# A change to a kernel

A Trainium2 kernel in raw Bass. Each change is traced through the code before it is run; then its result is given, and at the end why.

## The inputs

From the reference program:

~~~python
D_MODEL = 1024
BATCH = 1
SEQ = 256
DEPTH = 2
CHUNK = 64
MIX_WIDTH = D_MODEL
N_MIXERS = 4
GROUP_WIDTH = MIX_WIDTH // N_MIXERS
POOL_WINDOWS = (2, 4, 8, 16)
POOL_GROUP = GROUP_WIDTH // len(POOL_WINDOWS)
SGU_HEADS = 4
SGU_BLOCK = 128
SGU_HEAD_DIM = GROUP_WIDTH // SGU_HEADS
LRU_BLOCKS = 4
LRU_BLOCK_DIM = GROUP_WIDTH // LRU_BLOCKS
CONV_WIDTH = 4
LRU_C = 8.0
HGRN_HEADS = 4
HGRN_HEAD_DIM = GROUP_WIDTH // HGRN_HEADS
N_IN_SLICES = 9
IN_WIDTH = N_IN_SLICES * GROUP_WIDTH
D_FF = 7 * D_MODEL // 2
N_EXPERTS = 8
TOP_K = 2
N_DENSE = (DEPTH + 1) // 2
N_MOE = DEPTH // 2
EPS = 1e-6
MIN_FORGET = 1e-30
kernel_name = 'hybrid_stream_block'
~~~

The reference program's inputs, by name, type and shape:

~~~text
x: float32 [1, 256, 1024]
c: float32 [1, 1024]
w_mod: float32 [2, 1024, 6144]
b_mod: float32 [2, 6144]
norm_mix: float32 [2, 1024]
norm_ffn: float32 [2, 1024]
norm_final: float32 [1024]
w_in: float32 [2, 1024, 2304]
w_out: float32 [2, 1024, 1024]
pool_w: float32 [2, 4, 64, 64]
pool_scale: float32 [2, 256]
pool_out_norm: float32 [2, 256]
sgu_ws: float32 [2, 4, 128, 128]
sgu_b: float32 [2, 4, 128]
sgu_out_norm: float32 [2, 256]
conv_w: float32 [2, 4, 256]
conv_b: float32 [2, 256]
lru_wa: float32 [2, 4, 64, 64]
lru_ba: float32 [2, 256]
lru_wx: float32 [2, 4, 64, 64]
lru_bx: float32 [2, 256]
lru_lambda: float32 [2, 256]
lru_out_norm: float32 [2, 256]
hgrn_gamma: float32 [2, 256]
hgrn_out_norm: float32 [2, 256]
ffn_w1: float32 [1, 1024, 3584]
ffn_w3: float32 [1, 1024, 3584]
ffn_w2: float32 [1, 3584, 1024]
router_w: float32 [1, 1024, 8]
router_b: float32 [1, 8]
moe_w1: float32 [1, 8, 1024, 3584]
moe_w3: float32 [1, 8, 1024, 3584]
moe_w2: float32 [1, 8, 3584, 1024]
~~~

## The kernel

This version passes the check below. Parts that the changes do not touch are left out, as marked.

~~~python
from contextlib import ExitStack
import concourse.bass as bass
from concourse import mybir
P = 128
D = 1024
KB = D // P
T = 256
TT = T // P
DEPTH = 2
G = 256
CB = G // P
HD = 64
# ... lines 13 to 17 left out
W = 512
# ... lines 19 to 24 left out
C = 16
NC = T // C
CT_ = P // C
# ... lines 28 to 45 left out
COLS = {n: i * G for i, n in enumerate(("pa", "pu", "pv", "px", "pg", "dq", "dfz", "di", "dg"))}
GROUPS = ("dfz", "di", "dq", "px", "pg", "pv", "dg", "pu", "pa")
WIN_ORDER = (3, 2, 1, 4, 0)
MOD_PARTS = ("sh1", "sc1", "sh2", "sc2", "g1", "g2")
MOD_COL = {"sh1": 0, "sc1": 1, "g1": 2, "sh2": 3, "sc2": 4, "g2": 5}
# ... lines 51 to 60 left out
QUARTER = {u: m for m, u in enumerate(QUARTERS)}
# ... lines 62 to 64 left out
WIDE = 2 * W
# ... lines 66 to 76 left out
def last_unit(kind, J):
    return max(2 * i + 1 for i, c in enumerate(MOE_ORDER) if c[:2] == (kind, J))
class Steps:
    def __init__(self, sem, names):
        self.sem, self.names = sem, names
        self.count = 0
        self.index = {n: i + 1 for i, n in enumerate(names)}
    def at(self, name, rep=0):
        return rep * len(self.names) + self.index[name]
    def said(self, name):
        assert self.names[self.count % len(self.names)] == name, (self.names[self.count % len(self.names)], name)
        self.count += 1
# ... lines 89 to 96 stand in the diff
        ("params neg abs min gm gd0 gd1 gs gr p0 p1 c1 lb0 lb1 lbo lbn ls lk0 lk1").split(),
    "pre_a":
        ("c gexp lexp lln").split(),
    "pre_t":
        ("c rows").split(),
    "mod_v":
        ("c0k0 c0k1 c0k2 c0k3 c0k4 c0k5 c0k6 c0k7 c1k0 c1k1 c1k2 c1k3 c1k4 c1k5 c1k6 c1k7").split(),
    "first_v":
        ("c0k0 c0k1 c0k2 c0k3 c0k4 c0k5 c1k0 c1k1 c1k2 c1k3 c1k4 c1k5").split(),
    "mod_t":
        ("sum").split(),
    "mod_e":
        ("add fin").split(),
    "gate_t":
        ("sum").split(),
    "gate_v":
        ("g0 g1").split(),
    "norm_v":
        ("rc0 xn0 rc1 xn1 h2 h3 h6 h7").split(),
    "norm_a":
        ("sq0 rt0 sq1 rt1 h0 h1 h4 h5").split(),
# ... lines 118 to 131 stand in the diff
    "tri_e":
        ("e").split(),
    "tri_q":
        ("q").split(),
    "chain_v":
        ("s").split(),
    "res_v":
        ("r0 r1 r2 r3 r4 r5 r6 r7").split(),
    "ffn_v":
# ... lines 141 to 193 left out
def hybrid_stream_block(nc, a, out):
    ctx = ExitStack()
    with ctx:
        def sb(name, shape, dt=F32):
            return ctx.enter_context(nc.sbuf_tensor(name, shape, dt))
        def sem(name):
            return ctx.enter_context(nc.semaphore(name))
# ... lines 201 to 203 left out
        ring_low = sb("ring_low", [P, RING, KB * W], F32R)
        x = sb("x", [P, TT, D])
        shared = ExitStack()
        h_high = shared.enter_context(nc.sbuf_tensor("h_high", [P, KB, T], F32R))
        shared.close()
        xn = sb("xn", [P, TT, D])
        y_t = xn[:, :, :].rearrange("p t (b c) -> p (t b) c", c=T)
        mod_tmp = sb("mod_tmp", [P, KB])
        mod_col = sb("mod_col", [P, DEPTH * 4, KB])
        gate_row = sb("gate_row", [P, D])
        consts = sb("consts", [P, 7, P])
# ... lines 215 to 220 stand in the diff
        params = sb("params", [P, DEPTH, NROWS])
        c_row = sb("c_row", [KB, P])
        c_act = sb("c_act", [P, KB])
        lru_k = sb("lru_k", [P, DEPTH, 2, CB])
        floor_col = sb("floor_col", [P, DEPTH, 3, CB])
        small = sb("small", [P, 16, 8])
        sgu_bias = sb("sgu_bias", [NH, P])
        norm_s = sb("norm_s", [P, 4, TT])
# ... lines 229 to 231 left out
        shared.enter_context(nc.sbuf_tensor("mod_acc_place", [P, 2, D], F32R))
        tmp_r = shared.enter_context(nc.sbuf_tensor("tmp_r", [P, 14, G * CB], F32R))
# ... lines 234 to 237 left out
        tmp = low.enter_context(nc.sbuf_tensor("tmp", [P, 14, G * CB], F32))
        v_wide = low.enter_context(nc.sbuf_tensor("v_wide", [P, 2, W], F32))
        tri = low.enter_context(nc.sbuf_tensor("tri", [P, C, NC, C], F32))
        state = low.enter_context(nc.sbuf_tensor("state", [P, CB, NC, HD], F32))
# ... lines 242 to 246 left out
        s_full = v_wide[:, :, :].rearrange("p t (h n) -> p t h n", h=NH)
        prow = tmp[0:NROWS, 0, 0:DEPTH * P].rearrange("p (l n) -> p l n", l=DEPTH)
        low.close()
        moe_mem = ExitStack()
        def mb(name, shape, dt=F32):
            return moe_mem.enter_context(nc.sbuf_tensor(name, shape, dt))
# ... lines 253 to 274 left out
        bank = [ctx.enter_context(nc.psum_tensor(f"bank{i}", [P, W], F32)) for i in range(8)]
# ... lines 276 to 295 left out
        mix_v, mix_a, mix_t = steps("mix_v"), steps("mix_a"), steps("mix_t")
# ... lines 297 to 309 left out
        def done(eng, ins, s, name, rep=0):
# ... lines 311 to 407 left out
        def _(eng):
            for n, (key, src, _) in enumerate(chunks):
# ... lines 410 to 418 left out
                if key == ("mod", 0, "sc1", 1):
                    eng.dma_start(dst[:, 0:KB // 2, :], src[:, 0:KB // 2, :]).then_inc(s_early, 16)
                    eng.dma_start(dst[:, KB // 2:, :], src[:, KB // 2:, :]).then_inc(landed[n % RING], 16)
                else:
                    eng.dma_start(dst, src).then_inc(landed[n % RING], 16)
            def load_pass(q):
                for c in range(NE * NCH):
# ... lines 426 to 435 left out
                    if kind == "w2":
                        src = we.rearrange("(b p) n -> p b n", p=P)[:, j * W // P:(j + 1) * W // P, :]
                        dst = place.rearrange("p (b n) -> p b n", n=D)
                    else:
                        cols = len(GROUPS_OF[j]) * W
                        k = KB * W // cols
                        src = we.rearrange("(k p) n -> p k n", p=P)[:, half * k:(half + 1) * k, j * WIDE:j * WIDE + cols]
                        dst = place.rearrange("p (k n) -> p k n", n=cols)
                    eng.dma_start(dst, src).then_inc(landed[(NPRE + c) % RING], 16)
# ... lines 445 to 453 left out
        def _(eng):
            def load_blocks(l):
                for k, w in enumerate((a["pool_w"], a["lru_wa"], a["lru_wx"])):
                    for q in range(2):
                        eng.dma_start(blocks[q * HD:(q + 1) * HD, k, :, q * HD:(q + 1) * HD],
# ... lines 459 to 463 left out
            def load_gate(l, part):
                col = MOD_COL[part] * D
                eng.dma_start(gate_row[:, :], a["b_mod"][l:l + 1, col:col + D].to_broadcast([P, D]))\
                   .then_inc(s_gate, 16)
            consts_made = 0
            def made(ins):
                nonlocal consts_made
                consts_made += 1
                ins.then_inc(s_const, 1)
                eng.wait_ge(s_const, consts_made)
            made(eng.memset(consts[:, :, :], 1.0))
            made(eng.affine_select(out=ident, in_=ident, compare_op=ALU.is_equal, fill=0.0, base=0,
                                   pattern=[[-1, P]], channel_multiplier=1))
            made(eng.affine_select(out=triu, in_=triu, compare_op=ALU.is_ge, fill=0.0, base=0,
                                   pattern=[[1, P]], channel_multiplier=-1))
            made(eng.affine_select(out=before, in_=before, compare_op=ALU.is_ge, fill=0.0, base=-1,
                                   pattern=[[1, P]], channel_multiplier=-1))
            made(eng.affine_select(out=head_ones[:, 0:HD], in_=head_ones[:, 0:HD], compare_op=ALU.is_ge, fill=0.0,
                                   base=HD - 1, pattern=[[0, HD]], channel_multiplier=-1))
            made(eng.affine_select(out=head_ones[:, HD:P], in_=head_ones[:, HD:P], compare_op=ALU.is_ge, fill=0.0,
                                   base=-HD, pattern=[[0, HD]], channel_multiplier=1))
            made(eng.iota(iota_f, [[1, P]], base=0, channel_multiplier=0, allow_small_or_imprecise_dtypes=True))
            made(eng.tensor_copy(head_sel[:, 0:1], head_ones[:, 0:1]))
            made(eng.tensor_copy(head_sel[:, 1:2], head_ones[:, HD:HD + 1]))
            made(eng.memset(eps_col[:, :], EPS))
            assert consts_made == FIRST_CONSTS
            made(eng.memset(scan_keep[:, :], 1.0))
            made(eng.memset(scan_keep[:, 0:T:C], 0.0))
            made(eng.memset(chunk_of[:, :], 1.0))
            made(eng.affine_select(out=chunk_of[:, :], in_=chunk_of[:, :], compare_op=ALU.is_ge, fill=0.0, base=0,
# ... lines 494 to 499 stand in the diff
            made(eng.affine_select(out=row_sel[:, :, :], in_=row_sel[:, :, :], compare_op=ALU.is_ge, fill=0.0,
                                   base=0, pattern=[[P, CB], [1, P]], channel_multiplier=-HD))
            made(eng.memset(x_pad[:, :, :], 0.0))
            made(eng.memset(blocks[:, :, :, :], 0.0))
            made(eng.memset(tri[:, :, :, :], 0.0))
            made(eng.memset(state[:, :, 0, :], 0.0))
            assert consts_made == MIX_CONSTS
            arrived(eng, ("mod", 0, "sc1", 1))
# ... lines 508 to 511 left out
            made(eng.memset(band_a[:, :, :], 1.0))
            for g, win in enumerate(WINDOWS):
                made(eng.memset(band_a[:, g, :], 1.0 / win))
                for t in range(win - 1):
                    made(eng.memset(band_a[:, g, t:t + 1], 1.0 / (t + 1)))
                made(eng.memset(band_b[:, g, :], 1.0 / win))
                for m, n in ((band_a[:, g, :], EDGE), (band_b[:, g, :], P)):
                    made(eng.affine_select(out=m, in_=m, compare_op=ALU.is_ge, fill=0.0, base=0,
                                           pattern=[[1, n]], channel_multiplier=-1))
                    made(eng.affine_select(out=m, in_=m, compare_op=ALU.is_ge, fill=0.0, base=win - 1,
                                           pattern=[[-1, n]], channel_multiplier=1))
                    made(eng.tensor_tensor(m[:, 0:P], m[:, 0:P], ident, ALU.subtract))
            assert consts_made == N_CONSTS
# ... lines 525 to 537 left out
            eng.dma_start(gate_row[:, :], a["norm_final"].rearrange("(o d) -> o d", o=1).to_broadcast([P, D]))\
               .then_inc(s_gate, 16)
        @block.tensor
        def _(eng):
            mm = nc.tensor.matmul
            def row_sum_columns(l, part):
# ... lines 544 to 552 left out
                for k in range(KB):
                    ins = mm(b[:, n * KB + k:n * KB + k + 1], mod_acc[:, n % 2, k * P:(k + 1) * P], ones[:, 0:1],
                             start=not more, stop=True, skip_group_check=more)
                mark(ins.then_inc(mod_t.sem, 1), mod_t, "sum")
            def first_columns(n, half):
                key = ("mod", 0, MOD_PARTS[n], half)
                arrived(eng, key)
                for k in range(DVE_K, KB):
                    for i in range(KB // 2):
                        c = n * KB + half * KB // 2 + i
                        mm(mod_bank(0, n)[:, c:c + 1], wide(key)[:, k, i * P:(i + 1) * P], c_act[:, k:k + 1],
                           start=half == 0 and k == DVE_K and i == 0, stop=False, skip_group_check=True)
            def row_sum_wide(l, which, b):
# ... lines 566 to 568 left out
                for half in range(2):
                    ins = mm(b[half][:, :], ones, mod_acc[:, n % 2, half * W:(half + 1) * W], start=True, stop=True)
# ... lines 571 to 583 left out
            def mixers(l):
                free = {"px": (mix_a, "sig"), "pg": (mix_v, "v"), "pv": (mix_a, "q"), "dg": (mix_a, "xp"),
                        "pu": (mix_a, "gate_c"), "pa": (mix_a, "gv1")}
                def project(name):
# ... lines 588 to 594 left out
                    for i in range(2):
                        for k in range(KB):
                            if name == "dfz" and i == 0 and k % 2 == 0:
                                h_made(2 * l, k)
                            if name in ("di", "pv", "pa"):
                                ins = mm(b[:, i * G:(i + 1) * G], h_t[:, k, i * P:(i + 1) * P], w[:, k, off:off + G],
                                         start=k == 0, stop=k == KB - 1)
                            else:
                                ins = mm(b[:, i * T:(i + 1) * T], w[:, k, off + i * P:off + (i + 1) * P], h_t[:, k, :],
                                         start=k == 0, stop=k == KB - 1)
                    mark(ins.then_inc(mix_t.sem, 1), mix_t, name)
                def channel_sum(b, src, name):
                    for i in range(CB):
                        ins = mm(b[:, 0:T], ones, src[:, i * T:(i + 1) * T], start=i == 0, stop=i == CB - 1)
                    mark(ins.then_inc(mix_t.sem, 1), mix_t, name)
                project("dfz")
                eng.wait_ge(s_ws, 32 * (l + 1))
                for h in range(NH):
                    ins = nc.tensor.transpose(bank[3][:, h * P:(h + 1) * P], ws_t[:, h, :], ident)
                mark(ins.then_inc(mix_t.sem, 1), mix_t, "ws")
                project("di")
                project("dq")
                eng.wait_ge(mix_a.sem, mix_a.at("kh", l))
                for tt in range(TT):
                    for i in range(CB):
                        ins = nc.tensor.transpose(bank[4][:, tt * G + i * P:tt * G + (i + 1) * P],
                                                  tmp[:, 4, i * T + tt * P:i * T + (tt + 1) * P], ident)
# ... lines 622 to 633 stand in the diff
                eng.wait_ge(mix_v.sem, mix_v.at("xc1", l))
                eng.wait_ge(s_blk, 96 * (l + 1))
                eng.wait_ge(chain_v.sem, chain_v.at("s", l * CHAIN + CHAIN - 1))
                for k, name in ((1, "wa"), (2, "wx")):
                    for i in range(CB):
                        ins = mm(bank[3 + k][:, i * T:(i + 1) * T], blocks[:, k, i, :], tmp[:, 7, i * T:(i + 1) * T],
                                 start=True, stop=True)
                    mark(ins.then_inc(mix_t.sem, 1), mix_t, name)
                def scores(i):
                    for r in range(C):
                        eng.wait_ge(tri_q.sem, tri_q.at("q", (l * CB + i) * C + r))
                        for tt in range(TT):
                            c0 = (tt * CB + i) * 2 * C
                            ins = mm(bank[6][:, c0 + r:c0 + 2 * C:C],
                                     tri[:, r, tt * CT_:(tt + 1) * CT_, :].rearrange("p i s -> p (i s)"),
# ... lines 649 to 651 left out
                project("dg")
                if l == 0:
                    row_sum_columns(0, "sh2")
                project("pu")
                project("pa")
                scores(1)
                eng.wait_ge(mix_v.sem, mix_v.at("wst", l))
                for tt in range(TT):
                    eng.wait_ge(mix_v.sem, mix_v.at(f"sf{tt}", l))
                    for h in range(NH):
                        q, i = h % 2, h // 2
                        mm(bank[3][q * HD:(q + 1) * HD, i * T + tt * P:i * T + (tt + 1) * P],
                           tmp[:, 6, tt * G + h * HD:tt * G + (h + 1) * HD], s_full[:, tt, h, :],
                           start=tt == 0 and i == 0, stop=False, skip_group_check=True)
                eng.wait_ge(mix_v.sem, mix_v.at("qt", l))
                for h in range(NH):
                    q, i = h % 2, h // 2
                    for c in range(1, NC):
                        ins = mm(bank[3][q * HD:(q + 1) * HD, i * T + c * C:i * T + (c + 1) * C],
                                 state[q * HD:(q + 1) * HD, i, c, :],
                                 tmp[q * HD:(q + 1) * HD, 3, i * T + c * C:i * T + (c + 1) * C],
# ... lines 673 to 675 left out
                eng.wait_ge(mix_v.sem, mix_v.at("wst", l))
                eng.wait_ge(mix_a.sem, mix_a.at("r1", l))
                for tt in range(TT):
                    for i in range(CB):
                        mm(bank[4][:, i * T + tt * P:i * T + (tt + 1) * P], row_sel[:, i, :], sgu_bias[:, :],
                           start=tt == 0 and i == 0, stop=False, skip_group_check=True)
                for tt in range(TT):
                    for h in range(NH):
                        q, i = h % 2, h // 2
                        ins = mm(bank[4][q * HD:(q + 1) * HD, i * T + tt * P:i * T + (tt + 1) * P],
                                 tmp[:, 4, tt * G + h * HD:tt * G + (h + 1) * HD], ws_t[:, h, :],
# ... lines 687 to 694 left out
                mark(mm(bank[7][:, :], head_ones, tmp[:, 2, :], start=True, stop=True).then_inc(mix_t.sem, 1),
                     mix_t, "ssd")
# ... lines 697 to 699 left out
                eng.wait_ge(mix_a.sem, mix_a.at("pa", l))
                eng.wait_ge(mix_v.sem, mix_v.at("sf1", l))
                eng.wait_ge(s_const, N_CONSTS)
# ... lines 703 to 709 left out
                mark(ins.then_inc(mix_t.sem, 1), mix_t, "aband")
# ... lines 711 to 938 left out
            for l in range(DEPTH):
                turn_xn(2 * l)
                if l == 0:
# ... lines 942 to 944 left out
                    mark(ins.then_inc(pre_t.sem, 1), pre_t, "rows")
                    first_columns(1, 1)
                    row_sum_columns(0, "sc1")
                    eng.wait_ge(s_const, MIX_CONSTS)
# ... lines 949 to 960 left out
        def _(eng):
# ... lines 962 to 989 left out
            def mod_columns(l, part):
# ... lines 991 to 996 left out
                if part.startswith("sh"):
                    done(eng, tt_(mod_tmp[:, :], b, bias, ALU.add).then_inc(mod_e.sem, 1), mod_e, "add", rep)
                    done(eng, nc.vector.tensor_copy(mod_col[:, rep, :], mod_tmp[:, :]).then_inc(mod_e.sem, 1),
                         mod_e, "fin", rep)
                else:
                    done(eng, stt(out=mod_tmp[:, :], in0=b, scalar=1.0, in1=bias, op0=ALU.add, op1=ALU.add).then_inc(mod_e.sem, 1),
# ... lines 1003 to 1005 left out
            def gate(l, which, b):
# ... lines 1007 to 1009 left out
                for half in range(2):
                    g = gate_row[:, half * W:(half + 1) * W]
                    done(eng, tt_(g, b[half][:, :], g, ALU.add).then_inc(gate_v.sem, 1), gate_v, f"g{half}", rep)
# ... lines 1013 to 1019 left out
            def norm_h(q):
                for b in (1, 3):
                    eng.wait_ge(norm_t.sem, norm_t.at(f"t{b}", q))
                    for i in range(2):
                        k = 2 * b + i
                        done(eng, ts_(h_t[:, k, :], bank[4 + b][:, i * T:(i + 1) * T],
                                      mod_col[:, 2 * q + 1, k:k + 1], mod_col[:, 2 * q, k:k + 1], ALU.mult, ALU.add).then_inc(norm_v.sem, 1),
                             norm_v, f"h{k}", q)
            def residual(rep, src, waits):
                t = h_t[:, 0:2, :].rearrange("p k t -> p (k t)") if rep < 3 else act_s[:, 0, :]
                for n in range(4):
# ... lines 1031 to 1033 left out
                    c = slice(half * W, (half + 1) * W)
                    done(eng, tt_(t, src[n], gate_row[:, c], ALU.mult).then_inc(res_v.sem, 1),
                         res_v, f"r{2 * n}", rep)
                    done(eng, tt_(x[:, tt, c], x[:, tt, c], t, ALU.add).then_inc(res_v.sem, 1),
                         res_v, f"r{2 * n + 1}", rep)
            def mixers(l):
                def v(ins, name):
                    done(eng, ins, mix_v, name, l)
                def t(i):
                    return tmp[:, i, :]
                eng.wait_ge(mix_t.sem, mix_t.at("ws", l))
                v(tt_(ws_t[:, :, :], bank[3][:, :].rearrange("p (h n) -> p h n", h=NH),
                      triu.unsqueeze(1).to_broadcast([P, NH, P]), ALU.mult).then_inc(mix_v.sem, 1), "wst")
                eng.wait_ge(mix_a.sem, mix_a.at("sig", l))
                for i in range(CB):
                    c = slice(i * T, (i + 1) * T)
                    v(ts_(t(1)[:, c], t(0)[:, c], floor_col[:, l, 1, i:i + 1], floor_col[:, l, 0, i:i + 1],
                          ALU.mult, ALU.add).then_inc(mix_v.sem, 1), f"f{i}")
                for i in range(CB):
                    c = slice(i * T, (i + 1) * T)
                    v(ts_(t(2)[:, c], t(0)[:, c], floor_col[:, l, 2, i:i + 1], floor_col[:, l, 1, i:i + 1],
                          ALU.mult, ALU.add).then_inc(mix_v.sem, 1), f"k{i}")
                v(ts_(t(3), t(1), LN_FLOOR, None, ALU.max).then_inc(mix_v.sem, 1), "fa")
                v(ts_(t(4), t(1), MIN_FORGET, LN_FLOOR, ALU.max, ALU.min).then_inc(mix_v.sem, 1), "fb")
                v(ts_(t(2), t(2), LN_FLOOR, None, ALU.max).then_inc(mix_v.sem, 1), "kc")
                eng.wait_ge(mix_a.sem, mix_a.at("lnb", l))
                v(tt_(t(3), t(3), t(4), ALU.add).then_inc(mix_v.sem, 1), "lf")
                for i in range(CB):
                    c = slice(i * T, (i + 1) * T)
                    v(nc.vector.tensor_tensor_scan(t(1)[:, c], scan_keep[:, :], t(3)[:, c], 0.0, ALU.mult, ALU.add).then_inc(mix_v.sem, 1),
                      f"b{i}")
                eng.wait_ge(mix_a.sem, mix_a.at("lnk", l))
                v(tt_(t(2), t(1), t(2), ALU.subtract).then_inc(mix_v.sem, 1), "bk")
                b4 = t(1).rearrange("p (n s) -> p n s", s=C)
                bk4 = t(2).rearrange("p (n s) -> p n s", s=C)
                v(tt_(t(4).rearrange("p (n s) -> p n s", s=C), b4[:, :, C - 1:C].to_broadcast([P, CB * NC, C]), bk4,
                      ALU.subtract).then_inc(mix_v.sem, 1), "kd")
                def differences(i):
                    for r in range(C):
# ... lines 1073 to 1078 left out
                        n = slice(i * NC, (i + 1) * NC)
                        done(eng, tt_(tri[:, r, :, 0:r + 1], b4[:, n, r:r + 1].to_broadcast([P, NC, r + 1]),
                                      bk4[:, n, 0:r + 1], ALU.subtract).then_inc(tri_d.sem, 1), tri_d, "d", rep)
                def times_q(i):
                    q4 = t(0).rearrange("p (n s) -> p n s", s=C)
                    for r in range(C):
                        rep = (l * CB + i) * C + r
                        eng.wait_ge(tri_e.sem, tri_e.at("e", rep))
                        n = slice(i * NC, (i + 1) * NC)
                        done(eng, tt_(tri[:, r, :, 0:r + 1], tri[:, r, :, 0:r + 1],
# ... lines 1089 to 1102 stand in the diff
                differences(0)
                values_by_chunk(0)
# ... lines 1105 to 1111 stand in the diff
                    c = slice(i * T, (i + 1) * T)
                    v(ts_(t(7)[:, c], x_pad[:, i, 0:T], par("conv_w", l, i), par("conv_b", l, i), ALU.mult, ALU.add).then_inc(mix_v.sem, 1),
                      f"cv{i}0")
                    for k in range(1, CONV):
                        v(stt(out=t(7)[:, c], in0=x_pad[:, i, k:k + T], scalar=par("conv_w", l, k * CB + i),
# ... lines 1117 to 1123 stand in the diff
                for c in range(NC - 1):
                    for i in range(CB):
                        u = bank[(6 if i == 0 else 4) + c // CT_][:, (c % CT_) * HD:(c % CT_ + 1) * HD]
                        done(eng, stt(out=state[:, i, c + 1, :], in0=state[:, i, c, :],
                                      scalar=ea[:, i * NC + c:i * NC + c + 1], in1=u, op0=ALU.mult, op1=ALU.add).then_inc(chain_v.sem, 1),
                             chain_v, "s", l * CHAIN + c * CB + i)
                v(tt_(t(3), t(3), t(0), ALU.mult).then_inc(mix_v.sem, 1), "qt")
                if l == 0:
                    mod_part(0, 2)
                differences(1)
                times_q(1)
                if l == 0:
                    mod_columns(0, "sh2")
                eng.wait_ge(mix_a.sem, mix_a.at("a1", l))
                v(tt_(t(11), t(10), t(10), ALU.mult).then_inc(mix_v.sem, 1), "a2")
                eng.wait_ge(mix_a.sem, mix_a.at("th1", l))
                v(stt(out=t(11), in0=t(11), scalar=1.0, in1=t(8), op0=ALU.add, op1=ALU.mult).then_inc(mix_v.sem, 1),
                  "m")
                v(ts_(t(11), t(11), 0.0, None, ALU.max).then_inc(mix_v.sem, 1), "m0")
                v(tt_(t(9), t(9), t(7), ALU.mult).then_inc(mix_v.sem, 1), "ix")
                eng.wait_ge(mix_a.sem, mix_a.at("sm", l))
                v(tt_(t(9), t(11), t(9), ALU.mult).then_inc(mix_v.sem, 1), "bb")
                for i in range(CB):
                    c = slice(i * T, (i + 1) * T)
                    v(nc.vector.tensor_tensor_scan(t(8)[:, c], t(10)[:, c], t(9)[:, c], 0.0, ALU.mult, ALU.add).then_inc(mix_v.sem, 1),
                      f"hs{i}")
# ... lines 1150 to 1156 stand in the diff
                    v(tt_(s_full[:, tt, :, :].rearrange("p h (j r) -> p h j r", r=C),
                          sc.unsqueeze(2).to_broadcast([P, NH, CT_, C]),
                          chunk_of[:, :].unsqueeze(1).unsqueeze(3).to_broadcast([P, NH, CT_, C]), ALU.mult).then_inc(mix_v.sem, 1),
                      f"sf{tt}")
                eng.wait_ge(mix_a.sem, mix_a.at("gv1", l))
                v(ts_(small[:, 1, 0:2], small[:, 0, 0:2], -1.0 / G, None, ALU.mult).then_inc(mix_v.sem, 1), "mu")
                for tt in range(TT):
                    c = slice(tt * G, (tt + 1) * G)
                    v(ts_(t(4)[:, c], t(4)[:, c], small[:, 1, tt:tt + 1], None, ALU.add).then_inc(mix_v.sem, 1),
# ... lines 1166 to 1168 left out
                for tt in range(TT):
                    c = slice(tt * G, (tt + 1) * G)
# ... lines 1171 to 1181 left out
                for i in range(CB):
                    c = slice(i * T, (i + 1) * T)
                    v(stt(out=y_t[:, 6 + i, :], in0=t(2)[:, c], scalar=par("hgrn_out", l, i), in1=t(13)[:, c],
                          op0=ALU.mult, op1=ALU.mult).then_inc(mix_v.sem, 1), f"yd{i}")
                for n, (name, at, rt, src, par_name) in enumerate((("c", 4, 9, 12, "lru_out"), ("b", 2, 10, 7, "sgu_out"),
# ... lines 1187 to 1190 left out
                    for i in range(CB):
                        c = slice(i * T, (i + 1) * T)
                        v(stt(out=y_t[:, at + i, :], in0=t(src)[:, c], scalar=par(par_name, l, i), in1=r,
                              op0=ALU.mult, op1=ALU.mult).then_inc(mix_v.sem, 1), f"y{name}{i}")
            def mod_step(n, step):
# ... lines 1196 to 1205 left out
                for k in range(first, first + 2):
                    if k == 0:
                        ins = ts_(dst, wide(key)[:, 0, :], c_act[:, 0:1], None, ALU.mult)
                    else:
                        ins = stt(out=dst, in0=wide(key)[:, k, :], scalar=c_act[:, k:k + 1], in1=dst,
                                  op0=ALU.mult, op1=ALU.add)
# ... lines 1212 to 1216 left out
            def ffn():
                for half in range(2):
                    k = slice(half * KB // 2, (half + 1) * KB // 2)
# ... lines 1220 to 1222 left out
                for m, (kind, j, hb) in enumerate(QUARTERS):
                    if m >= HIGHS:
                        quarter_rest(m)
                    if m >= 2 and QUARTERS[m - 2][0] == "w3" and QUARTERS[m - 2][2] % 2 == 1:
# ... lines 1227 to 1232 left out
                        done(eng, tt_(tmp[:, 2 + 2 * (jj % 2) + i, :], tmp[:, i, :], bank[2 + i][:, :], ALU.mult).then_inc(ffn_v.sem, 1),
# ... lines 1234 to 1249 left out
            def routing():
# ... lines 1251 to 1255 left out
                m1, f1, m2, d, r, er = (route_c[:, i, :, :] for i in range(6))
# ... lines 1257 to 1261 left out
                for n, (src, m, s) in enumerate(((lg, m1, sel1), (lg2, m2, sel2))):
                    done_(nc.vector.tensor_reduce(m, src, X, ALU.max).then_inc(route_v.sem, 1), f"max{n}")
                    done_(tt_(eq, src, wide_(m), ALU.is_equal).then_inc(route_v.sem, 1), f"eq{n}")
                    done_(stt(out=cand, in0=eq, scalar=-100.0, in1=ids, op0=ALU.mult, op1=ALU.add).then_inc(route_v.sem, 1),
                          f"cand{n}")
                    done_(nc.vector.tensor_reduce(f1, cand, X, ALU.min).then_inc(route_v.sem, 1), f"first{n}")
                    done_(tt_(s, cand, wide_(f1), ALU.is_equal).then_inc(route_v.sem, 1), f"pick{n}")
                    if n == 0:
                        done_(stt(out=lg2, in0=s, scalar=-3e38, in1=lg, op0=ALU.mult, op1=ALU.add).then_inc(route_v.sem, 1),
                              "lg2")
                done_(tt_(sel, sel1, sel2, ALU.add).then_inc(route_v.sem, 1), "sel")
# ... lines 1273 to 1281 left out
                done_(ts_(r, er, 1.0, None, ALU.add).then_inc(route_v.sem, 1), "one")
# ... lines 1283 to 1286 left out
                done_(tt_(wt, wt, w, ALU.add).then_inc(route_v.sem, 1), "wt")
# ... lines 1288 to 1304 left out
            def dispatch_again(e, u, rep):
                src = chosen[:, :, e, :] if isinstance(e, int) else \
                    chosen[:, :, bass.ds(e, 1), :].rearrange("p c o t -> p c (o t)")
                done(eng, nc.vector.tensor_copy(choice[:, u, :, :], src).then_inc(choice_v.sem, 1), choice_v, "c", rep - NE)
# ... lines 1309 to 1386 left out
            def experts(q):
                if q:
                    done(eng, ts_(chosen[:, 0, 0:NE, :], chosen[:, 0, 0:NE, :], float(-SLOTS), None, ALU.add).then_inc(slot_v.sem, 1),
# ... lines 1390 to 1410 left out
            eng.wait_ge(pre_t.sem, pre_t.at("rows"))
# ... lines 1412 to 1414 left out
            pv = lambda ins, name: done(eng, ins, pre_v, name)
# ... lines 1416 to 1421 left out
            pv(ts_(sm(0), lam, -1.0, None, ALU.mult).then_inc(pre_v.sem, 1), "neg")
            pv(tt_(sm(1), sm(0), lam, ALU.max).then_inc(pre_v.sem, 1), "abs")
            pv(ts_(sm(2), lam, 0.0, None, ALU.min).then_inc(pre_v.sem, 1), "min")
            r = ROWS["gamma"][0]
            g0, g1 = params[:, 0, r:r + CB], params[:, 0, r + CB:r + 2 * CB]
            pv(tt_(small[:, 3, 0:CB], g0, g1, ALU.max).then_inc(pre_v.sem, 1), "gm")
            pv(tt_(small[:, 4, 0:CB], g0, small[:, 3, 0:CB], ALU.subtract).then_inc(pre_v.sem, 1), "gd0")
            pv(tt_(small[:, 4, CB:2 * CB], g1, small[:, 3, 0:CB], ALU.subtract).then_inc(pre_v.sem, 1), "gd1")
            eng.wait_ge(pre_a.sem, pre_a.at("gexp"))
            e0, e1 = small[:, 5, 0:CB], small[:, 5, CB:2 * CB]
            pv(tt_(small[:, 3, 0:CB], e0, e1, ALU.add).then_inc(pre_v.sem, 1), "gs")
            pv(nc.vector.reciprocal(small[:, 3, 0:CB], small[:, 3, 0:CB]).then_inc(pre_v.sem, 1), "gr")
            pv(tt_(e0, e0, small[:, 3, 0:CB], ALU.mult).then_inc(pre_v.sem, 1), "p0")
            pv(tt_(e1, e1, small[:, 3, 0:CB], ALU.mult).then_inc(pre_v.sem, 1), "p1")
            pv(tt_(e1, e0, e1, ALU.add).then_inc(pre_v.sem, 1), "c1")
            pv(tt_(floor_col[:, 0, 0, :], e0, e0, ALU.subtract).then_inc(pre_v.sem, 1), "lb0")
            pv(tt_(floor_col[:, 1, 0, :], e1, e0, ALU.subtract).then_inc(pre_v.sem, 1), "lb1")
            pv(ts_(floor_col[:, :, 1, :], floor_col[:, :, 0, :], -1.0, 1.0, ALU.mult, ALU.add).then_inc(pre_v.sem, 1),
               "lbo")
            pv(ts_(floor_col[:, :, 2, :], floor_col[:, :, 0, :], 1.0, -1.0, ALU.mult, ALU.add).then_inc(pre_v.sem, 1),
               "lbn")
            eng.wait_ge(pre_a.sem, pre_a.at("lln"))
            pv(tt_(sm(2), sm(2), sm(7), ALU.subtract).then_inc(pre_v.sem, 1), "ls")
            pv(ts_(lru_k[:, :, 0, :], sm(2), LRU_C, None, ALU.mult).then_inc(pre_v.sem, 1), "lk0")
            pv(ts_(lru_k[:, :, 1, :], sm(2), -LRU_C, None, ALU.mult).then_inc(pre_v.sem, 1), "lk1")
            eng.wait_ge(s_const, MIX_CONSTS)
# ... lines 1448 to 1476 left out
        def _(eng):
# ... lines 1478 to 1500 left out
            def mixers(l):
                def s(ins, name):
                    done(eng, ins, mix_a, name, l)
                def t(i):
                    return tmp[:, i, :]
                eng.wait_ge(mix_t.sem, mix_t.at("dfz", l))
                s(act(t(0), bank[0][:, :], ACT.Sigmoid).then_inc(mix_a.sem, 1), "sig")
                eng.wait_ge(mix_v.sem, mix_v.at("fa", l))
                s(act(t(3), t(3), ACT.Ln).then_inc(mix_a.sem, 1), "lna")
                eng.wait_ge(mix_v.sem, mix_v.at("fb", l))
                s(act(t(4), t(4), ACT.Ln, scale=1.0 / LN_FLOOR).then_inc(mix_a.sem, 1), "lnb")
                eng.wait_ge(mix_v.sem, mix_v.at("kc", l))
                s(act(t(2), t(2), ACT.Ln).then_inc(mix_a.sem, 1), "lnk")
                eng.wait_ge(mix_v.sem, mix_v.at("b1", l))
# ... lines 1515 to 1517 left out
                eng.wait_ge(mix_v.sem, mix_v.at("kd", l))
# ... lines 1519 to 1526 left out
                eng.wait_ge(mix_t.sem, mix_t.at("dq", l))
                s(act(t(0), bank[2][:, :], ACT.Silu).then_inc(mix_a.sem, 1), "q")
                eng.wait_ge(mix_t.sem, mix_t.at("kt", l))
                s(act(t(5), bank[4][:, :], ACT.Copy).then_inc(mix_a.sem, 1), "kt")
                eng.wait_ge(mix_t.sem, mix_t.at("px", l))
# ... lines 1532 to 1534 left out
                eng.wait_ge(mix_t.sem, mix_t.at("pg", l))
                s(act(t(12), bank[1][:, :], ACT.Gelu_apprx_tanh).then_inc(mix_a.sem, 1), "gate_c")
                eng.wait_ge(mix_t.sem, mix_t.at("pv", l))
# ... lines 1538 to 1542 left out
                for name, b, dst, bias in (("r", 4, 8, "lru_ba"), ("i", 5, 9, "lru_bx")):
                    eng.wait_ge(mix_t.sem, mix_t.at("wa" if name == "r" else "wx", l))
# ... lines 1545 to 1558 left out
                eng.wait_ge(mix_t.sem, mix_t.at("dg", l))
# ... lines 1560 to 1567 left out
                s(act(small[:, 3, 0:2], small[:, 2, 0:2], ACT.Sqrt, bias=eps_col[:, 0:1], scale=1.0 / G).then_inc(mix_a.sem, 1),
                  "rv")
                eng.wait_ge(mix_t.sem, mix_t.at("pu", l))
                s(act(t(7), bank[1][:, :], ACT.Gelu_apprx_tanh).then_inc(mix_a.sem, 1), "gu")
                eng.wait_ge(mix_t.sem, mix_t.at("pa", l))
                s(act(t(11), bank[2][:, :], ACT.Copy).then_inc(mix_a.sem, 1), "pa")
                eng.wait_ge(mix_t.sem, mix_t.at("o", l))
                s(act(t(2), bank[3][:, :], ACT.Square).then_inc(mix_a.sem, 1), "sqd")
                eng.wait_ge(mix_t.sem, mix_t.at("ssd", l))
                s(act(t(5), bank[7][:, :], ACT.Sqrt, bias=eps_col[:, 0:1], scale=1.0 / HD).then_inc(mix_a.sem, 1),
                  "rtd")
                eng.wait_ge(mix_t.sem, mix_t.at("ssc", l))
                s(act(t(9)[:, 0:T], bank[5][:, 0:T], ACT.Sqrt, bias=eps_col[:, 0:1], scale=1.0 / G).then_inc(mix_a.sem, 1),
                  "rtc")
                eng.wait_ge(mix_t.sem, mix_t.at("aband", l))
# ... lines 1583 to 1585 left out
                eng.wait_ge(mix_t.sem, mix_t.at("ssb", l))
                s(act(t(10)[:, 0:T], bank[7][:, 0:T], ACT.Sqrt, bias=eps_col[:, 0:1], scale=1.0 / G).then_inc(mix_a.sem, 1),
# ... lines 1588 to 1597 left out
                s(act(t(2)[:, 0:T], bank[5][:, 0:T], ACT.Sqrt, bias=eps_col[:, 0:1], scale=1.0 / G).then_inc(mix_a.sem, 1),
# ... lines 1599 to 1604 left out
            def ffn():
# ... lines 1606 to 1610 left out
                for m, (kind, j, hb) in enumerate(QUARTERS):
# ... lines 1612 to 1614 left out
                    if m >= HIGHS and QUARTERS[m - HIGHS][0] == "w1" and QUARTERS[m - HIGHS][2] % 2 == 1:
# ... lines 1616 to 1619 left out
                        done(eng, act(tmp[:, i, :], bank[i][:, :], ACT.Silu).then_inc(ffn_a.sem, 1),
# ... lines 1621 to 1625 left out
            def at_highs(j):
# ... lines 1627 to 1630 left out
                done(eng, act(gated_high(j), tmp[:, a0:a0 + 2, :], ACT.Copy).then_inc(part_a.sem, 1),
# ... lines 1632 to 1738 left out
            for name, src in (("norm_mix", a["norm_mix"]), ("norm_ffn", a["norm_ffn"]),
# ... lines 1740 to 1744 left out
                eng.dma_start(prow[r:r + k, :, :], src.rearrange("l (r p) -> r l p", p=P)).then_inc(s_rows, 16)
# ... lines 1746 to 1757 left out
            eng.wait_ge(s_const, MIX_CONSTS)
# ... lines 1759 to 1800 left out
~~~

## The check

Each version is built for the chip and then run in the instruction-level simulator with its race detector on. The run must end, and the outputs must be finite and agree with the reference within bounds. A version can fail by a data race, a semaphore race, a deadlock, NaN or inf, wrong values, a read of memory that it has not written, or a refusal by the build. The simulator fills memory that was never written with NaN and refuses most reads of bytes that still belong to an earlier tile. The race detector takes semaphore waits and drains, with what follows from them, as order. Queue order serves between TensorE's matmuls and transposes, except in the row-tile case below; on another engine it does not order a compute instruction's write after an earlier compute instruction's read, whatever the distance. It also counts as data races, when nothing orders them, two engines on one PSUM bank and 32-partition quadrant, reads included; two matmuls from different row tiles of one tiling mode into one bank and quadrant; and two Pool instructions in which different Q7 cores both read or both write the same 16 partitions, the cores being counted from each operand's start partition. A wait on an engine's compute instruction covers its earlier compute instructions. Most reads of SBUF or PSUM bytes last written under another tensor's name are refused, padding included.

## Change 1, to the kernel above

~~~diff
--- before.py
+++ after.py
@@ -89,8 +89,8 @@
 N_ROW_LOADS = 17
 FIRST_CONSTS = 10
 DVE_K = 6
-MIX_CONSTS = 22
-N_CONSTS = 81
+MIX_CONSTS = 23
+N_CONSTS = 82
 CHAIN = CB * (NC - 1)
 STEPS = {
     "pre_v":
@@ -118,14 +118,14 @@
     "norm_t":
         ("t0 t1 t2 t3").split(),
     "mix_v":
-        ("wst f0 f1 k0 k1 fa fb kc lf b0 b1 bk kd v vx0 vx1 vx2 vx3 vx4 vx5 vx6 vx7 cv00 cv01 cv02 xc0 "
+        ("wst f0 f1 k0 k1 fa fb kc lf b0 b1 bk kd v vx0 vx1 vx2 vx3 cv00 cv01 cv02 xc0 "
          "cv10 cv11 cv12 xc1 qt a2 m m0 ix bb hs0 hs1 yc_raw sf0 sf1 mu vc0 vc1 rvr vn0 vn1 yb_raw rec_d "
          "od yd0 yd1 rec_c yc0 yc1 rec_b yb0 yb1 rec_a ya0 ya1").split(),
     "mix_a":
         ("sig lna lnb lnk eb ea kh q kt xp gate_c gv0 gv1 r0 r1 i0 i1 a0 a1 th0 th1 sm gate_d sqc sv0 sv1 "
          "rv gu pa sqd rtd rtc pd sqb rtb ps0 ps1 sqa rta").split(),
     "mix_t":
-        ("dfz ws di dq kt px u0 u1 u2 u3 u4 u5 u6 u7 pg pv wa wx sc0 dg pu pa sc1 o z ssd ssc aband ssb "
+        ("dfz ws di dq kt px u0 u1 u2 u3 pg pv wa wx sc0 dg pu pa sc1 o z ssd ssc aband ssb "
          "apool ssa wout0 wout1 wout2 wout3").split(),
     "tri_d":
         ("d").split(),
@@ -215,6 +215,7 @@
         ident, ones, head_ones, triu, lower, before, iota_f = (consts[:, i, :] for i in range(7))
         scan_keep = sb("scan_keep", [P, T])
         chunk_of = sb("chunk_of", [P, CT_])
+        half_chunk = sb("half_chunk", [P, CT_ // 2])
         head_sel = sb("head_sel", [P, 2])
         row_sel = sb("row_sel", [NH, CB, P])
         eps_col = sb("eps_col", [P, 1])
@@ -494,6 +495,7 @@
                                    pattern=[[-C, CT_]], channel_multiplier=1))
             made(eng.affine_select(out=chunk_of[:, :], in_=chunk_of[:, :], compare_op=ALU.is_ge, fill=0.0,
                                    base=C - 1, pattern=[[C, CT_]], channel_multiplier=-1))
+            made(eng.tensor_tensor(half_chunk[:, :], chunk_of[:, 0:CT_ // 2], chunk_of[:, CT_ // 2:], ALU.add))
             made(eng.memset(row_sel[:, :, :], 1.0))
             made(eng.affine_select(out=row_sel[:, :, :], in_=row_sel[:, :, :], compare_op=ALU.is_ge, fill=0.0,
                                    base=HD - 1, pattern=[[-P, CB], [-1, P]], channel_multiplier=HD))
@@ -622,12 +624,17 @@
                 mark(ins.then_inc(mix_t.sem, 1), mix_t, "kt")
                 project("px")
                 eng.wait_ge(mix_a.sem, mix_a.at("kt", l))
-                for n, (i, tt, q) in enumerate((i, tt, q) for i in range(CB) for tt in range(TT) for q in range(2)):
-                    h = 2 * i + q
+                for n, (i, tt) in enumerate((i, tt) for i in range(CB) for tt in range(TT)):
                     eng.wait_ge(mix_v.sem, mix_v.at(f"vx{n}", l))
                     b = bank[6 + tt] if i == 0 else bank[4 + tt]
-                    ins = mm(b[q * HD:(q + 1) * HD, :], tmp[:, 5, tt * G + h * HD:tt * G + (h + 1) * HD],
-                             v_wide[:, n % 2, :], start=True, stop=True)
+                    v2 = v_wide[:, n % 2, :].rearrange("p (j c) -> p j c", c=2 * HD)
+                    for q in range(2):
+                        h = 2 * i + q
+                        for rows in range(2):
+                            r = slice(rows * HD, (rows + 1) * HD)
+                            o = b[q * HD:(q + 1) * HD, rows * T:(rows + 1) * T].rearrange("p (j c) -> p j c", c=HD)
+                            ins = mm(o, tmp[r, 5, tt * G + h * HD:tt * G + (h + 1) * HD],
+                                     v2[r, :, q * HD:(q + 1) * HD], start=True, stop=True)
                     mark(ins.then_inc(mix_t.sem, 1), mix_t, f"u{n}")
                 project("pg")
                 project("pv")
@@ -1089,14 +1096,13 @@
                                       q4[:, n, r:r + 1].to_broadcast([P, NC, r + 1]), ALU.mult).then_inc(tri_q.sem, 1),
                              tri_q, "q", rep)
                 def values_by_chunk(n):
-                    i, tt, q = n // (2 * TT), n // 2 % TT, n % 2
-                    h = 2 * i + q
+                    i, tt = n // TT, n % TT
                     if n >= 2:
                         eng.wait_ge(mix_t.sem, mix_t.at(f"u{n - 2}", l))
-                    src = t(6)[:, tt * G + h * HD:tt * G + (h + 1) * HD]
-                    v(tt_(v_wide[:, n % 2, :].rearrange("p (j c) -> p j c", j=CT_),
-                          src.unsqueeze(1).to_broadcast([P, CT_, HD]),
-                          chunk_of[:, :].unsqueeze(2).to_broadcast([P, CT_, HD]), ALU.mult).then_inc(mix_v.sem, 1),
+                    src = t(6)[:, tt * G + i * P:tt * G + (i + 1) * P]
+                    v(tt_(v_wide[:, n % 2, :].rearrange("p (j c) -> p j c", c=P),
+                          src.unsqueeze(1).to_broadcast([P, CT_ // 2, P]),
+                          half_chunk[:, :].unsqueeze(2).to_broadcast([P, CT_ // 2, P]), ALU.mult).then_inc(mix_v.sem, 1),
                       f"vx{n}")
                 eng.wait_ge(mix_t.sem, mix_t.at("di", l))
                 v(nc.vector.tensor_copy(t(6), bank[1][:, :]).then_inc(mix_v.sem, 1), "v")
@@ -1105,7 +1111,7 @@
                 values_by_chunk(1)
                 eng.wait_ge(mix_a.sem, mix_a.at("q", l))
                 times_q(0)
-                for n in range(2, 8):
+                for n in range(2, 4):
                     values_by_chunk(n)
                 eng.wait_ge(mix_a.sem, mix_a.at("xp", l))
                 for i in range(CB):
@@ -1117,7 +1123,7 @@
                               in1=t(7)[:, c], op0=ALU.mult, op1=ALU.add).then_inc(mix_v.sem, 1),
                           f"cv{i}{k}" if k < CONV - 1 else f"xc{i}")
                 eng.wait_ge(mix_a.sem, mix_a.at("ea", l))
-                eng.wait_ge(mix_t.sem, mix_t.at("u7", l))
+                eng.wait_ge(mix_t.sem, mix_t.at("u3", l))
                 if l:
                     eng.wait_ge(mix_t.sem, mix_t.at("o", l - 1))
                 ea = small[:, 8:12, :].rearrange("p a b -> p (a b)")
@@ -1150,7 +1156,7 @@
                 v(tt_(t(12), t(12), t(8), ALU.mult).then_inc(mix_v.sem, 1), "yc_raw")
                 if l == 0:
                     mod_part(0, 3)
-                eng.wait_ge(mix_t.sem, mix_t.at("u7", l))
+                eng.wait_ge(mix_t.sem, mix_t.at("u3", l))
                 eng.wait_ge(mix_t.sem, mix_t.at("sc1", l))
                 for tt in range(TT):
                     sc = bank[6][:, tt * NH * C:(tt + 1) * NH * C].rearrange("p (h r) -> p h r", r=C)
~~~

### Trace

1. The hunks.
- Constants: `MIX_CONSTS` 22→23, `N_CONSTS` 81→82 (targets on `s_const`).
- Step lists: `mix_v` loses vx4..vx7, `mix_t` loses u4..u7.
- New SBUF tensor `half_chunk`, [128, 4] fp32.
- Pool: one new `made(...)` writes `half_chunk` from two halves of `chunk_of`.
- TensorE u loop: 4 trips of 4 matmuls; operands sliced to partitions `r`; output in banks 6, 7, 4, 5, sliced by `q` in partitions and `rows` in columns.
- Vector `values_by_chunk`: source 128 columns wide, mask `half_chunk`, output `v_wide` as [128, 4, 128].
- Vector: `range(2, 8)` becomes `range(2, 4)`.
- Vector: two waits move from `u7` to `u3` on `mix_t.sem`.

2. Constant counts. `FIRST_CONSTS` = 10. After it come `scan_keep` 2 (12), `chunk_of` 3 (15), `half_chunk` 1 (16), `row_sel` 3 (19), and the memsets of `x_pad`, `blocks`, `tri`, `state` (23). This equals `MIX_CONSTS` = 23. One instruction is added before `N_CONSTS`, so 81 + 1 = 82. Both asserts hold.

3. Who writes `half_chunk`, and is it ordered? `CT_` = 128/16 = 8, so the tensor is [128, 4]. The Pool `tensor_tensor` writes all of it under its own name. Its neighbours go through `made`, which ends in `eng.wait_ge(s_const, consts_made)`. So the second `affine_select` on `chunk_of` has completed before it starts, and the `row_sel` memset starts after it completes. All three operands are in SBUF and start at partition 0, so each Q7 core keeps its own 16 partitions. The reader is VectorE, which runs `eng.wait_ge(s_const, MIX_CONSTS)` after `lk1`; 23 covers increment 16. The call of `mixers` is among the lines left out. `half_chunk` holds 16 bytes per partition, and the SBUF total cannot be formed from the printed lines.

4. Value of the mask. The two selects keep `chunk_of[p, j]` where p − 16j ≥ 0 and 15 + 16j − p ≥ 0, so it is 1 for j = p//16. Then `half_chunk[p, j]` = `chunk_of[p, j]` + `chunk_of[p, j+4]`. For p = 20 the 1 is at j = 1. For p = 70, chunk 4, it is at j = 0. For p = 127, chunk 7, it is at j = 3. The mask is the chunk index within each 64-row half.

5. Step names. Vector emits vx0 and vx1 from the two direct calls, then vx2 and vx3 from the loop, matching the list. TensorE marks u0..u3 between `px` and `pg`, matching `mix_t`. No printed line still names vx4..vx7 or u4..u7. Waits are computed through `at`, so the shorter lists shift all values alike.

6. `values_by_chunk`, by trips. n=0: i=0, tt=0, `src` columns 0:128, slot 0. n=1: i=0, tt=1, columns 256:384, slot 1. n=2: i=1, tt=0, columns 128:256, slot 0, after a wait on u0. n=3: i=1, tt=1, columns 384:512, slot 1, after a wait on u1. The order agrees with the TensorE `enumerate((i, tt) ...)`. Shapes are [128, 4, 128] on all three operands, 512 elements = `W`. Can a slot be rewritten while matmuls read it? `u0` is incremented by the last of the four matmuls. The Trainium skill, "TensorE: Matmul & The Clock Gate", states that matmuls start and end in program order, so that increment covers the other three. The slot reuse is closed by `mix_t.at(f"u{n - 2}", l)`.

7. Removed waits. Vector loses the waits on u2..u5 that vx4..vx7 carried. TensorE loses those on vx4..vx7. The next Vector block writes `t(7)` and reads `x_pad` behind its own wait on `xp`, and touches neither `v_wide` nor the banks. The chain reads banks 6, 7, 4, 5 after the wait on `u3`, the last u matmul. The `s_full` writes into `v_wide` follow the waits on `u3` and `sc1`. The overwrite of bank 4 (i=1, tt=0) still follows `mix_a.at("kt", l)`. Nothing needed goes with the removed trips.

8. Matmul shapes and values, trip n=0, bank 6.
- q=0, rows=0: lhsT `tmp[0:64, 5, 0:64]`, rhs `v2[0:64, :, 0:64]` as [64, 4, 64], output partitions 0:64, columns 0:256.
- q=0, rows=1: lhsT `tmp[64:128, 5, 0:64]`, rhs `v2[64:128, :, 0:64]`, output partitions 0:64, columns 256:512.
- q=1, rows=0 and rows=1: lhsT columns 64:128, output partitions 64:128, the same two column ranges.
K=64, M=64, N=256, within one bank, and both operands start on the same partition. The chain reads chunk c at columns `(c % CT_) * HD`. Chunk 5 lies at 320:384, which is rows=1, j=1 (256 + 64). Its tokens 80..95 are in partitions 64:128 with mask j=1. The layout is the one the chain expects. Each matmul has `start=True, stop=True`: the second clears the bank's written-bits but leaves the data, and nothing accumulates onto the first. The arithmetic is consistent with the earlier version.

9. Row tiles. Do two matmuls of different row tiles write one bank and quadrant without order? The row position follows the start partition of lhsT and rhs: 0 for rows=0, 64 for rows=1. Both are 64×64, so the tiling mode is the same. For q=0 both write `b[0:64, ...]`, which is quadrants 0 and 1 of bank 6; only the columns differ. They are issued back to back in `for rows in range(2)`. The only wait in the trip is `mix_v.at(f"vx{n}", l)`, ahead of all four, and the only increment is on the last `ins`. No semaphore wait or drain stands between rows=0 and rows=1. The Trainium skill, "PSUM — Partial Sum Buffer", states that different row tiles cannot access one bank at the same time, that software must synchronise them, and that disjoint columns of a bank × quadrant still collide. The check's rules exclude queue order across row tiles of one tiling mode and count this very pair as a data race. The earlier version used K=128 from partition 0, one row tile. The suspicion does not close: the first two matmuls of u0 in layer 0 conflict on bank 6.

10. Remaining trips. q=1 repeats the pattern on quadrants 2 and 3 of bank 6. n=1 does so in bank 7, n=2 in bank 4, n=3 in bank 5, and layer 1 repeats all of it. The printed `o` matmuls also slice rows by `q`, but there the output slice is `bank[3][q * HD:(q + 1) * HD, ...]` with the same `q`, so the two row tiles write different quadrants; they differ from the new pair.

11. Weighing. Counts, step names, masks, indices and cross-engine waits hold, and the operands meet the tile-position rules (0 and 64), so the printed lines give no ground for a refusal at build. One fault is found, and it does not depend on the schedule: the rows=0 and rows=1 matmuls of step 9 share a bank and quadrant with nothing ordering them. The run is expected to stop with a data race at the second matmul of u0 in layer 0, on bank 6.

Verdict before the run: it fails with a data race (chance of passing: 4 in 100).

### Result

The version failed with a data race.

~~~text
PsumBankConflict: PSUM bank conflict (core 0): PE WRITE(bank6) and the earlier PE WRITE(bank6) both use PSUM bank 6, partitions 0-31, and nothing orders them: the earlier instruction is PE instruction #140 and engine PE is only synchronized with PE instructions through #123. PSUM collision: two Tensor Engine matmuls from different row tiles (stationary operands at SBUF partitions 0 and 64, tiling mode 64x64) write the same PSUM bank quadrant (partitions 0-63 and 0-63) without ordering. The PE array runs different row tiles of one tiling mode concurrently; on trn2 this is NRT error 1004 (PSUM_COLLISION) at 4 or more fp32 columns per matmul and silently wrong sums at 1-2 columns.
Prior Instruction I-1220 :  PE Matmult wait:S[mix_v]>=15 out=[dt.float32@bank6_set:[[512, 64], [1, 256]]] in=[dt.float32@v_wide_set:[[1024, 64], [128, 4], [1, 64]], dt.float32@tmp_set+2560:[[7168, 64], [1, 64]]] start_tensor_calc=True stop_tensor_calc=True tile_size=(64, 64) tile_position=(0, 0) 
Current Instruction I-1221 :  PE Matmult out=[dt.float32@bank6_set+256:[[512, 64], [1, 256]]] in=[dt.float32@v_wide_set+65536:[[1024, 64], [128, 4], [1, 64]], dt.float32@tmp_set+461312:[[7168, 64], [1, 64]]] start_tensor_calc=True stop_tensor_calc=True tile_size=(64, 64) tile_position=(64, 0) 
~~~

## Trying a fix

Step 9 found this fault: instructions I-1220 and I-1221 are u0's `rows` 0 and 1 matmuls, tile positions (0, 0) and (64, 0), both writing bank 6. Giving each row tile its own bank needs no extra wait; the chain must follow the new layout.

~~~diff
--- before.py
+++ after.py
@@ -627,5 +627,5 @@
                 for n, (i, tt) in enumerate((i, tt) for i in range(CB) for tt in range(TT)):
                     eng.wait_ge(mix_v.sem, mix_v.at(f"vx{n}", l))
-                    b = bank[6 + tt] if i == 0 else bank[4 + tt]
+                    b = bank[6:8] if i == 0 else bank[4:6]
                     v2 = v_wide[:, n % 2, :].rearrange("p (j c) -> p j c", c=2 * HD)
                     for q in range(2):
@@ -633,5 +633,5 @@
                         for rows in range(2):
                             r = slice(rows * HD, (rows + 1) * HD)
-                            o = b[q * HD:(q + 1) * HD, rows * T:(rows + 1) * T].rearrange("p (j c) -> p j c", c=HD)
+                            o = b[rows][q * HD:(q + 1) * HD, tt * T:(tt + 1) * T].rearrange("p (j c) -> p j c", c=HD)
                             ins = mm(o, tmp[r, 5, tt * G + h * HD:tt * G + (h + 1) * HD],
                                      v2[r, :, q * HD:(q + 1) * HD], start=True, stop=True)
@@ -1130,5 +1130,6 @@
                 for c in range(NC - 1):
                     for i in range(CB):
-                        u = bank[(6 if i == 0 else 4) + c // CT_][:, (c % CT_) * HD:(c % CT_ + 1) * HD]
+                        at = c // CT_ * (CT_ // 2) + c % (CT_ // 2)
+                        u = bank[(6 if i == 0 else 4) + c // (CT_ // 2) % 2][:, at * HD:(at + 1) * HD]
                         done(eng, stt(out=state[:, i, c + 1, :], in0=state[:, i, c, :],
                                       scalar=ea[:, i * NC + c:i * NC + c + 1], in1=u, op0=ALU.mult, op1=ALU.add).then_inc(chain_v.sem, 1),
~~~

Banks 6 and 4 now receive only row tile 0, banks 7 and 5 only row tile 64, in every trip. Chunk 5 lies in bank 7 at 64:128, where the chain looks. Banks 7 and 5 are written one trip earlier, but no Vector step stands between vx0 and vx1 or vx2 and vx3. Step counts and space stay. Left-out uses of those banks and a fault hidden behind the first remain the risk; passing is likely. Chance of passing: 90 in 100.

The patched version passed the check.

The run confirms that the patched version builds, ends without a race and agrees with the reference, with both halves of the contraction and the remapped chain read in place; it was not run on a chip. The patch cures the fault: it adds no wait and takes back no part of the change, and only places results differently. The printed lines show no other place to mend.

## Why change 1 failed

The rule comes from the message and from the Trainium skill, "PSUM — Partial Sum Buffer": different row tiles of one tiling mode must not write one bank and quadrant at once, even in different columns, and queue order does not separate them. Before the change each u matmul contracted over all 128 partitions, one row tile, so queue order sufficed. A chip would be harmed too: that page gives error 1004 at 4 or more fp32 columns per matmul, and these write 256 (not run on a chip).

The trace in hindsight. Step 9 decided it, with its pair and its missing wait as the run reported them. Step 3 rested on left-out lines for the place of the Vector `mixers` call and for the SBUF total; the failing run reached the TensorE loop, so the build accepted the space and the operands. That run stopped before the values of steps 4 and 8 were compared; the patched version keeps the `half_chunk` mask and its outputs agree with the reference, though in another bank layout than step 8 describes. The trace named no second fault, and the runs showed none.

To carry over. When a change splits a matmul's contraction into partition slices such as 0:64 and 64:128, list the PSUM bank and quadrant that each slice writes. Different row tiles of one tiling mode need different banks or quadrants, or a semaphore wait or a drain between them; different columns of one bank do not separate them.
